# A change to a kernel

A Trainium2 kernel in Tile. Each change is traced through the code before it is run; then its result is given, and at the end why.

## The inputs

From the reference program:

~~~python
D_MODEL = 1024
BATCH = 1
SEQ = 256
DEPTH = 2
PLE_DIM = 256
N_EVEN = (DEPTH + 1) // 2
N_ODD = DEPTH // 2
DA_HEADS = 4
DA_HEAD_DIM = 64
DA_V_DIM = 2 * DA_HEAD_DIM
DA_QK_WIDTH = DA_HEADS * 2 * DA_HEAD_DIM
DA_WIDTH = DA_HEADS * DA_V_DIM
ROPE_THETA = 500000.0
ROT_DIM = DA_HEAD_DIM // 4
Q_BLOCK = 128
SC_WIDTH = 512
SC_WIDTH_CONV = 3
EVEN_IN_WIDTH = 3 * DA_QK_WIDTH // 2 * 2 // 2 * 0 + DA_QK_WIDTH * 2 + DA_WIDTH + 3 * SC_WIDTH
GM_WIDTH = D_MODEL
GM_GROUPS = 8
GM_GROUP_CH = GM_WIDTH // GM_GROUPS
GM_CHUNK = 128
D_FF = 2816
N_EXPERTS = 8
TOP_K = 2
MOE_BLOCK = 256
RMS_EPS = 1e-6
LN_EPS = 1e-5
kernel_name = "hybrid_diffattn_shortconv_gmlp_moe_ple"
_drawn_inputs = setup_inputs
def setup_inputs(seed: int = 0) -> dict:
    key = jax.random.key(seed)
    ks = list(jax.random.split(key, 40))
    cnt = [0]
    def nk():
        cnt[0] += 1
        return ks[cnt[0] - 1]
    def nrm(shape, scale):
        return scale * jax.random.normal(nk(), shape, jnp.float32)
    def gain(shape):
        return 1.0 + nrm(shape, 0.05)
    x = nrm((BATCH, SEQ, D_MODEL), 1.0)
    p = nrm((DEPTH, BATCH, SEQ, PLE_DIM), 1.0)
    positions = (jax.random.randint(nk(), (BATCH, 1), 0, 1024, jnp.int32)
                 + jnp.arange(SEQ, dtype=jnp.int32)[None, :])
    dsc = D_MODEL ** -0.5
    return {
        "x": x,
        "p": p,
        "positions": positions,
        "ln_mix": gain((DEPTH, D_MODEL)),
        "ln_ffn": gain((DEPTH, D_MODEL)),
        "ln_ple": gain((DEPTH, D_MODEL)),
        "a_w_in": nrm((N_EVEN, D_MODEL, EVEN_IN_WIDTH), dsc),
        "a_lambda": nrm((N_EVEN, 4, DA_HEAD_DIM), 0.1),
        "a_subln": gain((N_EVEN, DA_V_DIM)),
        "a_conv_w": nrm((N_EVEN, SC_WIDTH, SC_WIDTH_CONV), SC_WIDTH_CONV ** -0.5),
        "a_w_out": nrm((N_EVEN, DA_WIDTH + SC_WIDTH, D_MODEL), (DA_WIDTH + SC_WIDTH) ** -0.5),
        "ffn_w1": nrm((N_EVEN, D_MODEL, D_FF), dsc),
        "ffn_w3": nrm((N_EVEN, D_MODEL, D_FF), dsc),
        "ffn_w2": nrm((N_EVEN, D_FF, D_MODEL), D_FF ** -0.5),
        "c_w_in": nrm((N_ODD, D_MODEL, 2 * GM_WIDTH), dsc),
        "c_ln_g": gain((N_ODD, GM_WIDTH)),
        "c_ln_b": nrm((N_ODD, GM_WIDTH), 0.02),
        "c_w_s": nrm((N_ODD, GM_GROUPS, GM_CHUNK, GM_CHUNK), GM_CHUNK ** -0.5),
        "c_b_s": 1.0 + nrm((N_ODD, GM_GROUPS, GM_CHUNK), 0.1),
        "c_w_out": nrm((N_ODD, GM_WIDTH, D_MODEL), GM_WIDTH ** -0.5),
        "router_w": nrm((N_ODD, D_MODEL, N_EXPERTS), dsc),
        "moe_w1": nrm((N_ODD, N_EXPERTS, D_MODEL, D_FF), dsc),
        "moe_w3": nrm((N_ODD, N_EXPERTS, D_MODEL, D_FF), dsc),
        "moe_w2": nrm((N_ODD, N_EXPERTS, D_FF, D_MODEL), D_FF ** -0.5),
        "ple_gate": nrm((DEPTH, D_MODEL, D_MODEL), dsc),
        "ple_proj": nrm((DEPTH, PLE_DIM, D_MODEL), PLE_DIM ** -0.5),
        "final_norm": gain((D_MODEL,)),
    }
def setup_inputs(seed=0):
    import zlib
    import numpy as np
    out = dict(_drawn_inputs(seed))
    spreads = {}
    factors = {'ln_ple': 3.459, 'c_ln_b': 4.948, 'c_ln_g': 3.056}
    for name, (base, spread) in spreads.items():
        noise = np.random.default_rng([zlib.crc32(name.encode()), seed]).standard_normal(out[name].shape)
        drawn = base * np.exp(spread * noise) if base else spread * noise
        out[name] = jnp.asarray(drawn.astype(out[name].dtype))
    for name, factor in factors.items():
        out[name] = (out[name] * factor).astype(out[name].dtype)
    return out
~~~

## The kernel

This version passes the check below. Parts that the changes do not touch are left out, as marked.

~~~python
import math
from contextlib import ExitStack
import numpy as np
import concourse.bass as bass
import concourse.tile as tile
from concourse import mybir
# ... lines 7 to 12 stand in the diff
ALU = mybir.AluOpType
AX = mybir.AxisListType
PSUM = bass.MemoryType.PSUM
P = 128
D = 1024
F = 2816
NE = 8
CAP = 128
SLICES = [384] * 6 + [256] * 2
SOFF = [sum(SLICES[:i]) for i in range(len(SLICES))]
# ... lines 23 to 40 stand in the diff
        off = 0
        for n in lens:
            self.chunks.append((i, off, n))
            off += n
    def rows(self, units):
        total = sum(u[3] for u in units)
        room = total % RAWC or RAWC
        i = 0
        while i < len(units):
            j, n = i, 0
            while j < len(units) and n < room:
                n += units[j][3]
                j += 1
            assert n == room
            parts, off, a = [], 0, i
            while a < j:
                b = a + 1
                while b < j and units[b][0] is units[a][0] and units[b][2:] == units[a][2:] \
                        and units[b][1] == units[b - 1][1] + 1:
                    b += 1
                w, k, c0, n1 = units[a]
                src = w[k * P:(k + b - a) * P, c0:c0 + n1].rearrange("(k p) f -> p k f", p=P)
                parts.append((off, n1, b - a, src))
                off += n1 * (b - a)
                a = b
            r = room % CVC or CVC
            self.add(parts, [r] + [CVC] * ((room - r) // CVC))
            i, room = j, RAWC
    def slab(self, w, s):
# ... lines 70 to 91 stand in the diff
        self.n_conv += 1
        if self.n_conv == len(self.chunks) or self.chunks[self.n_conv][0] != ti:
            self.loaded.pop(0)
# ... lines 95 to 101 stand in the diff
        hi, lo, m = self.cur
        o = self.pos
        self.pos += n
        assert self.pos <= m
        return hi[:, o:o + n], lo[:, o:o + n]
@with_exitstack
def decoder_trunk(ctx: ExitStack, tc: tile.TileContext, x, p, positions, ln_mix, ln_ffn, ln_ple, a_w_in,
                  a_lambda, a_subln, a_conv_w, a_w_out, ffn_w1, ffn_w3, ffn_w2, c_w_in, c_ln_g, c_ln_b,
                  c_w_s, c_b_s, c_w_out, router_w, moe_w1, moe_w3, moe_w2, ple_gate, ple_proj, final_norm,
                  out, stop=None):
# ... lines 112 to 125 stand in the diff
            ring = fixed[name]
# ... lines 127 to 151 stand in the diff
    pp1, pg1 = ple_proj[1], ple_gate[1]
    st.rows([(pp0, k, 0, 1024) for k in range(2)])
    for s in range(NSL):
        st.slab(ffn_w1[0], s)
        st.slab(ffn_w3[0], s)
    w2f = ffn_w2[0]
    st.rows([(w2f, k, 0, 1024) for k in range(22)])
    st.rows([(pg0, k, 0, 1024) for k in range(8)])
    for c in (1024, 0):
        st.rows([(ci, k, c, 1024) for k in range(8)])
    st.rows([(co, k, 0, 1024) for k in range(8)])
    def w2rows(w, s):
        return [(w, SOFF[s] // P + j, 0, 1024) for j in range(SLICES[s] // P)]
    steps = [(e, s) for e in range(NE) for s in range(NSL)]
# ... lines 166 to 184 stand in the diff
    nc.sync.dma_start(lam_in, bcast(a_lambda, 256))
    subl = cst.tile([P, 1], F32, name="subl")
    nc.sync.dma_start(subl, a_subln.rearrange("o p -> p o"))
    cw = cst.tile([P, 4, 3], F32, name="cw")
    nc.sync.dma_start(cw, a_conv_w[0].rearrange("(j p) w -> p j w", p=P))
    rw = cst.tile([P, 8, NE], F32, name="rw")
    nc.sync.dma_start(rw, router_w[0].rearrange("(k p) e -> p k e", p=P))
    st.prefetch()
    jp = cst.tile([P, P], F32, name="jp")
    G.iota(jp, pattern=[[1, P]], base=0, channel_multiplier=-1, allow_small_or_imprecise_dtypes=True)
    iota = cst.tile([P, P], F32, name="iota")
    G.iota(iota, pattern=[[1, P]], base=0, channel_multiplier=0, allow_small_or_imprecise_dtypes=True)
    ident = cst.tile([P, P], F32, name="ident")
# ... lines 198 to 221 stand in the diff
        def lo(self, k, tb=None):
# ... lines 223 to 232 stand in the diff
            for j in range(4):
                c = (q * 4 + j) * P
                T.transpose(b[:, j * P:(j + 1) * P], src[:, c:c + P], ident)
            bv = b.rearrange("p (a c) -> p a c", a=4)
            hi = tr.h[q][:, :, tb * P:(tb + 1) * P]
            S.activation(hi, bv, AF.Copy)
            V.tensor_sub(tr.l[q][:, :, tb * P:(tb + 1) * P], bv, hi.bitcast(F32))
    def norm_T(g, name, keep=False):
        tr, kept = Tr(name), []
        for tb in range(2):
            hn = t4(name="hn")
# ... lines 244 to 247 left out
    def mm3(o, ah, al, bh, bl, first, last, **kw):
        T.matmul(o, ah, bh, start=first, stop=False, **kw)
        T.matmul(o, ah, bl, start=False, stop=False, **kw)
        T.matmul(o, al, bh, start=False, stop=last, **kw)
    def lin_tok(tr, ks, banks, first=0, last=0, done=None, hook=None):
# ... lines 253 to 256 left out
        for gi, grp in enumerate(groups):
            ws = [st.take(512) for _ in grp]
# ... lines 259 to 281 left out
        for tb in range(2):
# ... lines 283 to 293 left out
    V.tensor_scalar(kk, kk, MAGIC, None, op0=ALU.subtract)
# ... lines 295 to 297 left out
    for c in (c1, c2, c3):
        V.scalar_tensor_tensor(ang, kk, -c, ang, op0=ALU.mult, op1=ALU.add)
    V.tensor_scalar(ang, ang, 3.1415925, -3.1415925, op0=ALU.min, op1=ALU.max)
    sin = cst.tile([P, 2, 8], F32, name="sin")
    cos = cst.tile([P, 2, 8], F32, name="cos")
    S.activation(sin, ang, AF.Sin)
    S.activation(cos, ang, AF.Sin, scale=0.5)
    V.tensor_mul(cos, cos, cos)
    V.tensor_scalar(cos, cos, -2.0, 1.0, op0=ALU.mult, op1=ALU.add)
    lam = cst.tile([P, 1], F32, name="lam")
    ls = cst.tile([P, 2], F32, name="ls")
    junk = t4(name="junk")
    for i in range(2):
        V.scalar_tensor_tensor(junk[:, :64], lam_in[:, i * 128:i * 128 + 64], 1.0,
                               lam_in[:, i * 128 + 64:i * 128 + 128], op0=ALU.mult, op1=ALU.mult,
# ... lines 313 to 331 stand in the diff
            cb = cos[:, tb:tb + 1, :].to_broadcast([P, 16, 8])
            sb = sin[:, tb:tb + 1, :].to_broadcast([P, 16, 8])
            r = t4((P, 4, 16, 8), name="rope")
            t1, t2 = t[:, :, 0:8], t[:, :, 8:16]
            V.tensor_mul(r[:, 0], t1, cb)
# ... lines 337 to 341 left out
            yield
            for hf, dst in ((0, qT), (1, kT)):
                b = bank("qkT")
                for j in range(4):
                    c = hf * 512 + j * P
# ... lines 347 to 403 stand in the diff
        bv = b.rearrange("p (a c) -> p a c", a=4)
        hi = cat.h[0][:, :, qb * P:(qb + 1) * P]
# ... lines 406 to 440 stand in the diff
            V.tensor_scalar(cv[:, j], cg[:, j], cw[:, j, 2:3], None, op0=ALU.mult)
            V.scalar_tensor_tensor(cv[:, j, 1:], cg[:, j, :255], cw[:, j, 1:2], cv[:, j, 1:],
                                   op0=ALU.mult, op1=ALU.add)
            V.scalar_tensor_tensor(cv[:, j, 2:], cg[:, j, :254], cw[:, j, 0:1], cv[:, j, 2:],
                                   op0=ALU.mult, op1=ALU.add)
    def conv_out(i, b):
# ... lines 447 to 474 stand in the diff
            for j in range(2):
                T.transpose(b[:, j * 256 + tb * P:j * 256 + (tb + 1) * P], pt[:, tb, j * P:(j + 1) * P], ident)
        bv = b.rearrange("p (a c) -> p a c", a=2)
        S.activation(pT[0], bv, AF.Copy)
        V.tensor_sub(pT[1], bv, pT[0].bitcast(F32))
        bk = [[bank("pp") for _ in range(2)] for _ in range(2)]
        for k in range(2):
            for hf in range(2):
                wh, wl = st.take(512)
# ... lines 484 to 497 stand in the diff
                sl = slice(hf * 512, (hf + 1) * 512)
                S.activation(gt[:, sl], bk[tb][hf], AF.Sigmoid)
                V.tensor_mul(gt[:, sl], gt[:, sl], pps[tb][:, sl])
                V.tensor_add(h[:, tb, sl], h[:, tb, sl], gt[:, sl])
        lin_tok(hT, range(8), bk, 4, 6, done)
# ... lines 503 to 512 stand in the diff
        for bks in (ab, b3):
            for k in range(8):
                wh, wl = st.take(SLICES[s])
                feat_piece(hT, k, wh, wl, nb, bks, 0, k == 0, k == 7)
        gt = t4((P, 4, 256), name="sil")
        for i in range(len(ab)):
            n = min(2, nb - 2 * i)
            f0 = SOFF[s] // P + 2 * i
            sl = gt[:, 2 * i:2 * i + n].rearrange("p a c -> p (a c)")
            S.activation(sl, ab[i][:, :n * 256], AF.Silu)
            V.tensor_mul(sl, b3[i][:, :n * 256], sl)
            for j in range(n):
# ... lines 525 to 531 stand in the diff
    ple(g_ple0, pps)
# ... lines 533 to 567 stand in the diff
        vn.append(t)
    lin_tok(hT, range(8), bk, 4, 6, vdone)
    ub = [bank("up") for _ in range(4)]
    for k in range(8):
# ... lines 572 to 578 stand in the diff
    for i in range(4):
        b = bank("sgp")
        for j in range(2):
            gi = 2 * i + j
            for tb in range(2):
                T.matmul(b[:, j * 256 + tb * P:j * 256 + (tb + 1) * P], vn[tb][:, gi * P:(gi + 1) * P],
                         wsT[:, gi], start=j == 0 and tb == 0, stop=True, skip_group_check=True)
        tmp = t4((P, 2, 2, P), name="sgt")
        V.tensor_add(tmp, b.rearrange("p (a t c) -> p a t c", a=2, t=2),
                     bs[:, 2 * i:2 * i + 2][:, :, None, :].to_broadcast([P, 2, 2, P]))
        tv = tmp.rearrange("p a t c -> p a (t c)")
        V.tensor_mul(tv, tv, uT[i // 2][:, (i % 2) * 2:(i % 2) * 2 + 2])
        hi = sg.h[i // 2][:, (i % 2) * 2:(i % 2) * 2 + 2]
# ... lines 592 to 601 stand in the diff
    rank = cst.tile([P, 2, NE], F32, name="rank")
    for tb in range(2):
        t = t4(name="hnk")
        rms(tb, g_ffn1, t)
        hn.append(t)
        tT = t4((P, 8, P), name="hnT")
        for q in range(2):
            b = bank("tp")
            for j in range(4):
                c = (q * 4 + j) * P
                T.transpose(b[:, j * P:(j + 1) * P], t[:, c:c + P], ident)
            S.activation(tT[:, q * 4:q * 4 + 4].rearrange("p a c -> p (a c)"), b, AF.Copy)
        b = bank("lg")
        for k in range(8):
            T.matmul(b[:, :NE], tT[:, k], rw[:, k], start=k == 0, stop=k == 7)
        lg = sm(NE, name="lg")
        V.tensor_copy(lg, b[:, :NE])
# ... lines 619 to 636 left out
        V.scalar_tensor_tensor(Gt[:, tb], oh[:, NE:], g0[:, 1:2], Gt[:, tb], op0=ALU.mult, op1=ALU.add)
    b = bank("rk")
    T.matmul(b[:, 0:NE], before, A[:, 0], start=True, stop=True, skip_group_check=True)
    T.matmul(b[:, NE:2 * NE], before, A[:, 1], start=False, stop=False, skip_group_check=True)
    T.matmul(b[:, NE:2 * NE], ones, A[:, 0], start=False, stop=True, skip_group_check=True)
    T.matmul(b[:, 2 * NE:3 * NE], ones, A[:, 0], start=False, stop=False, skip_group_check=True)
    T.matmul(b[:, 2 * NE:3 * NE], ones, A[:, 1], start=False, stop=True, skip_group_check=True)
    V.tensor_scalar(rank, A, -1e4, 1e4, op0=ALU.mult, op1=ALU.add)
    V.tensor_add(rank.rearrange("p t e -> p (t e)"), b[:, 0:2 * NE], rank.rearrange("p t e -> p (t e)"))
    cnt = cst.tile([P, NE + 1], F32, name="cnt")
    V.tensor_copy(cnt[:, :NE], b[:, 2 * NE:3 * NE])
    V.reduce_max(cnt[:, NE:NE + 1], cnt[:, :NE], axis=AX.X)
    cnt_i = cst.tile([P, NE + 1], I32, name="cnt_i")
    V.tensor_copy(cnt_i, cnt)
    rank2 = cst.tile([P, 2, NE], F32, name="rank2")
    V.tensor_scalar(rank2, rank, -float(CAP), None, op0=ALU.add)
    def prep(e, rk):
# ... lines 654 to 660 stand in the diff
                k = q * 4 + j
                for tb in range(2):
                    T.matmul(b[:, j * P:(j + 1) * P], hn[tb][:, k * P:(k + 1) * P], so[:, tb],
                             start=j == 0 and tb == 0, stop=tb == 1, skip_group_check=True)
            hi = xh[:, q * 4:q * 4 + 4].rearrange("p a c -> p (a c)")
            S.activation(hi, b, AF.Copy)
            V.tensor_sub(xl[:, q * 4:q * 4 + 4].rearrange("p a c -> p (a c)"), b, hi.bitcast(F32))
        b = bank("gp")
        for tb in range(2):
            T.transpose(b[:, tb * P:(tb + 1) * P], so[:, tb], ident)
        for tb in range(2):
            T.matmul(b[:, 256:257], so[:, tb], Gt[:, tb, e:e + 1], start=False, stop=tb == 1,
                     skip_group_check=True)
        gs = ohp.tile([P, 256], F32R, tag="gs", name="gs")
        S.activation(gs, b[:, :256], AF.Copy)
        gg = ohp.tile([P, 1], F32, tag="gg", name="gg")
        V.tensor_copy(gg, b[:, 256:257])
        return dict(xh=xh, xl=xl, gs=gs, gg=gg, y=None)
    def up(c, s, stream):
# ... lines 680 to 691 stand in the diff
    def turn(g, s):
        n = SLICES[s]
# ... lines 694 to 700 stand in the diff
    def down(c, s, t, stream):
        if c["y"] is None:
            c["y"] = [bank("y") for _ in range(2)]
        nb = SLICES[s] // P
        for j in range(nb):
            for hf in range(2):
                wh, wl = stream.take(512)
# ... lines 708 to 714 stand in the diff
            V.scalar_tensor_tensor(c["yl"][:, sl], c["y"][hf], c["gg"], c["yh"][:, sl].bitcast(F32),
                                   op0=ALU.mult, op1=ALU.subtract)
    def combine(c):
        for tb in range(2):
            for hf in range(2):
                sl = slice(hf * 512, (hf + 1) * 512)
                b = bank("cb")
# ... lines 722 to 728 stand in the diff
            g = up(ctxs[e], s, stream)
            if done is not None:
                combine(done)
                done = None
            if prev is not None:
                pe, ps, pt = prev
                down(ctxs[pe], ps, pt, stream)
                if ps == NSL - 1:
# ... lines 737 to 762 stand in the diff
                experts(es, rank2, st2)
# ... lines 764 to 773 stand in the diff
        'a_w_out', 'ffn_w1', 'ffn_w3', 'ffn_w2', 'c_w_in', 'c_ln_g', 'c_ln_b', 'c_w_s', 'c_b_s', 'c_w_out',
        'router_w', 'moe_w1', 'moe_w3', 'moe_w2', 'ple_gate', 'ple_proj', 'final_norm']
_OUTS = [((1, 256, 1024), 'float32')]
def kernel(**inputs):
    import concourse.bacc as _bacc
    from concourse.bass_utils import run_bass_kernel_spmd as _run
    nc = _bacc.Bacc("TRN2", target_bir_lowering=False, num_devices=1)
    arrays, args = {}, []
    for name in _INS:
        a = np.ascontiguousarray(inputs[name])
        arrays[f"in_{name}_dram"] = a
        args.append(nc.dram_tensor(f"in_{name}_dram", a.shape, mybir.dt.from_np(a.dtype),
                                   kind="ExternalInput").ap())
    for i, (shape, dtype) in enumerate(_OUTS):
        args.append(nc.dram_tensor(f"out_{i}_dram", shape, mybir.dt.from_np(np.dtype(dtype)),
# ... lines 789 to 793 left out
~~~

## The check

Each version is built for the chip and then run in the instruction-level simulator with its race detector on. The run must end, and the outputs must be finite and agree with the reference within bounds. A version can fail by a data race, a semaphore race, a deadlock, NaN or inf, wrong values, a read of memory that it has not written, or a refusal by the build. The simulator fills memory that was never written with NaN and refuses most reads of bytes that still belong to an earlier tile. Tile gives a tile its slot at its first write; tiles of one tag take their slots in the order in which the code first writes them, while other ready work may be reordered; a deadlock over slots is found when the kernel is built. The race detector takes semaphore waits and drains, with what follows from them, as order. Queue order serves between TensorE's matmuls and transposes, except in the row-tile case below; on another engine it does not order a compute instruction's write after an earlier compute instruction's read, whatever the distance. It also counts as data races, when nothing orders them, two engines on one PSUM bank and 32-partition quadrant, reads included; two matmuls from different row tiles of one tiling mode into one bank and quadrant; and two Pool instructions in which different Q7 cores both read or both write the same 16 partitions, the cores being counted from each operand's start partition. A wait on an engine's compute instruction covers its earlier compute instructions. Most reads of SBUF or PSUM bytes last written under another tensor's name are refused, padding included.

## Change 1, to the kernel above

~~~diff
--- before.py
+++ after.py
@@ -7,6 +7,7 @@
 from concourse._compat import with_exitstack
 F32 = mybir.dt.float32
 F32R = mybir.dt.float32r
+BF = mybir.dt.bfloat16
 I32 = mybir.dt.int32
 U32 = mybir.dt.uint32
 AF = mybir.ActivationFunctionType
@@ -23,18 +24,15 @@
 NSL = len(SLICES)
 RAWC = 3072
 CVC = 1536
-MANUAL = False
-RAWB = 6
-CVB = 3
-T4B = 20
+RAWA, RAWB = 5, 3
+CVA, CVB = 3, 1
 class Stream:
-    def __init__(self, nc, raw_pool, cv_pool, depth, ring=None):
-        self.ring = ring
-        self.nc, self.rp, self.cp, self.depth = nc, raw_pool, cv_pool, depth
+    def __init__(self, nc, raws, cvs, ring=None):
+        self.nc, self.raws, self.cvs, self.ring = nc, raws, cvs, ring
         self.specs, self.loaded, self.n_load = [], [], 0
         self.chunks, self.ready, self.n_conv = [], [], 0
         self.cur, self.pos, self.n_use = None, 0, 0
-        self.limit = None
+        self.limit, self.base, self.n_spare = None, 0, 0
     def add(self, parts, lens):
         i = len(self.specs)
         self.specs.append(parts)
@@ -70,22 +68,34 @@
         n = SLICES[s]
         src = w[:, SOFF[s]:SOFF[s] + n].rearrange("(k p) f -> p k f", p=P)
         self.add([(0, n, 8, src)], [4 * n, 4 * n])
-    def prefetch(self):
-        while self.n_load < len(self.specs) and len(self.loaded) < self.depth:
+    def prefetch(self, most=99):
+        depth = sum(n for _, n in self.raws) if not self.ring else len(self.ring)
+        while self.n_load < len(self.specs) and len(self.loaded) < min(depth, most):
             if self.ring:
-                t = self.ring[self.n_load % len(self.ring)]
+                t = self.ring[self.n_load % depth]
             else:
-                t = self.rp.tile([P, RAWC], F32, tag="raw", name="raw")
+                q = (self.n_load - self.base) % depth
+                pool = self.raws[0][0] if q < self.raws[0][1] else self.raws[1][0]
+                t = pool.tile([P, RAWC], F32, tag="raw", name="raw")
             for off, w, m, src in self.specs[self.n_load]:
                 self.nc.sync.dma_start(t[:, off:off + w * m].rearrange("p (k f) -> p k f", k=m), src)
             self.loaded.append((self.n_load, t))
             self.n_load += 1
+    def spare(self):
+        n = len(self.loaded) + self.n_spare
+        depth = sum(n for _, n in self.raws)
+        q = (self.n_load + self.n_spare - self.base) % depth
+        assert n < depth and self.n_load == len(self.specs)
+        self.n_spare += 1
+        return (self.raws[0][0] if q < self.raws[0][1] else self.raws[1][0]).tile([P, RAWC], F32, tag="raw",
+                                                                                 name="raw")
     def _convert(self):
         ti, off, n = self.chunks[self.n_conv]
         idx, raw = self.loaded[0]
         assert idx == ti
-        hi = self.cp.tile([P, CVC], F32R, tag="whi", name="whi")
-        lo = self.cp.tile([P, CVC], F32R, tag="wlo", name="wlo")
+        cp = self.cvs[self.n_conv % len(self.cvs)]
+        hi = cp.tile([P, CVC], F32R, tag="whi", name="whi")
+        lo = cp.tile([P, CVC], F32R, tag="wlo", name="wlo")
         self.nc.scalar.activation(hi[:, :n], raw[:, off:off + n], AF.Copy)
         self.nc.vector.tensor_sub(lo[:, :n], raw[:, off:off + n], hi[:, :n].bitcast(F32))
         self.ready.append((hi, lo, n))
@@ -95,7 +105,7 @@
             self.prefetch()
     def take(self, n):
         if self.cur is None or self.pos == self.cur[2]:
-            while self.n_conv < min(self.limit or len(self.chunks), self.n_use + CVB):
+            while self.n_conv < min(self.limit or len(self.chunks), self.n_use + len(self.cvs)):
                 self._convert()
             self.cur, self.pos = self.ready.pop(0), 0
             self.n_use += 1
@@ -112,14 +122,16 @@
     nc = tc.nc
     V, S, T, G = nc.vector, nc.scalar, nc.tensor, nc.gpsimd
     cst = ctx.enter_context(tc.tile_pool(name="cst", bufs=1))
-    rawp = ctx.enter_context(tc.tile_pool(name="rawp", bufs=RAWB))
-    cvp = ctx.enter_context(tc.tile_pool(name="cvp", bufs=CVB))
-    t4p = ctx.enter_context(tc.tile_pool(name="t4p", bufs=T4B))
     smp = ctx.enter_context(tc.tile_pool(name="smp", bufs=4))
     ohp = ctx.enter_context(tc.tile_pool(name="ohp", bufs=2))
-    psp = ctx.enter_context(tc.tile_pool(name="psp", bufs=8, space=PSUM))
-    if MANUAL:
-        ctx.enter_context(tc.manual_schedule())
+    psp = ctx.enter_context(tc.tile_pool(name="psp", bufs=4, space=PSUM))
+    rawp = ctx.enter_context(tc.tile_pool(name="rawp", bufs=RAWA))
+    cvp = ctx.enter_context(tc.tile_pool(name="cvp", bufs=CVA))
+    t4p = ctx.enter_context(tc.tile_pool(name="t4p", bufs=6))
+    scope = ExitStack()
+    ctx.enter_context(scope)
+    cvp2 = scope.enter_context(tc.tile_pool(name="cvp2", bufs=CVB))
+    big = [scope.enter_context(tc.tile_pool(name="t4b", bufs=14))]
     fixed = {}
     def t4(shape=(P, 1024), dt=F32, name="t4"):
         if name in fixed:
@@ -127,25 +139,30 @@
             ring.append(ring.pop(0))
             return ring[-1]
         return t4p.tile(list(shape), dt, tag="t4", name=name)
-    def bank(name="bank"):
-        return psp.tile([P, 512], F32, tag="bank", name=name)
+    def tb4(shape=(P, 1024), dt=F32, name="tb4"):
+        if name in fixed:
+            return t4(shape, dt, name)
+        return big[0].tile(list(shape), dt, tag="tb4", name=name)
+    def bank(name="bank", g="B"):
+        return psp.tile([P, 512], F32, tag="bank" + g, name=name)
     def sm(n=1, dt=F32, name="s"):
         return smp.tile([P, n], dt, tag=f"s{n}{dt}", name=name)
     def bcast(src, n, off=0):
         return bass.AP(tensor=src.tensor, offset=src.offset + off, ap=[[0, P], [1, n]])
     h = cst.tile([P, 2, D], F32, name="h")
     xs = x[0].rearrange("(t p) d -> p t d", p=P)
-    for tb in range(2):
-        nc.sync.dma_start(h[:, tb], xs[:, tb])
-    def gain(src, i):
+    def gain(src, i, eng=nc.gpsimd):
         t = t4(name="gain")
-        nc.sync.dma_start(t, bcast(src, D, i * D))
+        eng.dma_start(t, bcast(src, D, i * D))
         return t
-    g_mix0 = gain(ln_mix, 0)
-    st = Stream(nc, rawp, cvp, RAWB)
+    nc.sync.dma_start(h[:, 0], xs[:, 0])
+    g_mix0 = gain(ln_mix, 0, nc.sync)
+    nc.sync.dma_start(h[:, 1], xs[:, 1])
+    st = Stream(nc, [(rawp, RAWA)], [cvp] * CVA + [cvp2] * CVB)
     wi = a_w_in[0]
     CQK, CV, CB, CC, CH = 0, 1024, 1536, 2048, 2560
-    st.rows([(wi, k, CQK, 1024) for k in range(8)] + [(wi, k, c, 512) for c in (CV, CC, CH, CB) for k in range(8)])
+    st.rows([(wi, 0, CQK, 1024)])
+    st.rows([(wi, k, CQK, 1024) for k in range(1, 8)] + [(wi, k, c, 512) for c in (CV, CC, CH, CB) for k in range(8)])
     wo = a_w_out[0]
     st.rows([(wo, k, 0, 1024) for k in (4, 5, 6, 7, 0, 1, 2, 3)])
     pp0, pg0, ci, co = ple_proj[0], ple_gate[0], c_w_in[0], c_w_out[0]
@@ -166,19 +183,23 @@
     m1 = [moe_w1[0, e] for e in range(NE)]
     m3 = [moe_w3[0, e] for e in range(NE)]
     m2 = [moe_w2[0, e] for e in range(NE)]
-    def add_steps(stream, steps):
+    def add_steps(stream, steps, extra=None):
         prev = None
         for e, s in steps:
             stream.slab(m1[e], s)
             stream.slab(m3[e], s)
             if prev is not None:
                 stream.rows(w2rows(m2[prev[0]], prev[1]))
+            if extra and (e, s) == extra[0]:
+                stream.rows(extra[1])
             prev = (e, s)
         stream.rows(w2rows(m2[prev[0]], prev[1]))
-    add_steps(st, steps)
+    moe_tile, moe_chunk = len(st.specs), len(st.chunks)
+    at_pp1 = (NE - 1, 3)
+    add_steps(st, steps, (at_pp1, [(pp1, k, 0, 1024) for k in range(2)]))
     st.limit = len(st.chunks)
-    st.rows([(pp1, k, 0, 1024) for k in range(2)])
     st.rows([(pg1, k, 0, 1024) for k in range(8)])
+    st.prefetch(2)
     pos_i = cst.tile([P, 2], I32, name="pos_i")
     nc.sync.dma_start(pos_i, positions.rearrange("o (t p) -> p (o t)", p=P))
     lam_in = cst.tile([P, 256], F32, name="lam_in")
@@ -198,24 +219,26 @@
     V.tensor_scalar(ident, jp, 0.0, None, op0=ALU.is_equal)
     before = cst.tile([P, P], F32, name="before")
     V.tensor_scalar(before, jp, 0.0, None, op0=ALU.is_gt)
-    maskneg = cst.tile([P, P], F32, name="maskneg")
-    V.tensor_scalar(maskneg, jp, 0.0, -1e30, op0=ALU.is_gt, op1=ALU.mult)
+    identb = cst.tile([P, P], BF, name="identb")
+    V.tensor_scalar(identb, jp, 0.0, None, op0=ALU.is_equal)
+    maskb = cst.tile([P, P], BF, name="maskb")
+    V.tensor_scalar(maskb, jp, 0.0, -1e30, op0=ALU.is_gt, op1=ALU.mult)
     ones = cst.tile([P, P], F32, name="ones")
     V.memset(ones, 1.0)
     mhalf = cst.tile([P, 4], F32, name="mhalf")
     V.memset(mhalf, -0.5)
-    def rstd_of(ss, n, eps, m=1):
+    def rstd_of(ms, eps, m=1):
         v = sm(m, name="var")
-        V.tensor_scalar(v, ss, 1.0 / n, eps, op0=ALU.mult, op1=ALU.add)
+        G.tensor_scalar(v, ms, eps, None, op0=ALU.add)
         r = sm(m, name="rstd")
         G.tensor_tensor(r, v, mhalf[:, :m], op=ALU.pow)
         return r
-    def split_t4(shape, name):
-        return t4(shape, F32R, name + "h"), t4(shape, F32R, name + "l")
     class Tr:
-        def __init__(self, name, nb=8):
-            self.h = [t4((P, 4, 256), F32R, name + "h") for _ in range((nb + 3) // 4)]
-            self.l = [t4((P, 4, 256), F32R, name + "l") for _ in range((nb + 3) // 4)]
+        def __init__(self, name, nb=8, small=0):
+            nt = (nb + 3) // 4
+            al = [tb4] * (nt - small) + [t4] * small
+            self.h = [f((P, 4, 256), F32R, name + "h") for f in al]
+            self.l = [f((P, 4, 256), F32R, name + "l") for f in al]
         def hi(self, k, tb=None):
             a = self.h[k // 4][:, k % 4]
             return a if tb is None else a[:, tb * P:(tb + 1) * P]
@@ -223,10 +246,12 @@
             a = self.l[k // 4][:, k % 4]
             return a if tb is None else a[:, tb * P:(tb + 1) * P]
     def rms(tb, g, dst):
-        ss = sm(name="ss")
-        S.activation(dst, h[:, tb], AF.Square, accum_out=ss)
-        r = rstd_of(ss, D, 1e-6)
-        V.scalar_tensor_tensor(dst, h[:, tb], r, g, op0=ALU.mult, op1=ALU.mult)
+        ms = sm(name="ms")
+        S.activation(dst, h[:, tb], AF.Square, scale=D ** -0.5, accum_out=ms)
+        r = rstd_of(ms, 1e-6)
+        for hf in range(2):
+            sl = slice(hf * 512, (hf + 1) * 512)
+            V.scalar_tensor_tensor(dst[:, sl], h[:, tb, sl], r, g[:, sl], op0=ALU.mult, op1=ALU.mult)
     def transpose_split(tr, src, tb, nblk=8):
         for q in range(nblk // 4):
             b = bank("tp")
@@ -313,19 +338,20 @@
                                accum_out=ls[:, i:i + 1])
     S.activation(ls, ls, AF.Exp)
     V.tensor_sub(lam, ls[:, 0:1], ls[:, 1:2])
+    nlam = cst.tile([P, 1], F32, name="nlam")
     lam_init = 0.8 - 0.6 * math.exp(0.0)
-    V.tensor_scalar(lam, lam, lam_init, None, op0=ALU.add)
+    V.tensor_scalar(nlam, lam, lam_init, -1.0, op0=ALU.add, op1=ALU.mult)
     V.tensor_scalar(subl, subl, 1.0 - lam_init, None, op0=ALU.mult)
     cat = Tr("cat")
-    qk = [t4(name="qk") for _ in range(2)]
-    vv = t4((P, 2, 512), name="v")
-    bk = [[bank("qkp") for _ in range(2)] for _ in range(2)]
+    qk = [tb4(name="qk") for _ in range(2)]
+    vv = tb4((P, 2, 512), name="v")
+    bk = [[bank("qkp", "A") for _ in range(2)] for _ in range(2)]
     lin_tok(hT, range(8), bk, 4, 6)
     for tb in range(2):
         for hf in range(2):
-            S.activation(qk[tb][:, hf * 512:(hf + 1) * 512], bk[tb][hf], AF.Copy)
-    qT = t4((P, 4, 256), name="qT")
-    kT = t4((P, 4, 256), name="kT")
+            S.activation(qk[tb][:, hf * 512:(hf + 1) * 512], bk[tb][hf], AF.Copy, scale=0.125 if hf == 0 else 1.0)
+    qT = tb4((P, 4, 256), name="qT")
+    kT = tb4((P, 4, 256), name="kT")
     def attn_pre():
         for tb in range(2):
             t = qk[tb].rearrange("p (g d) -> p g d", d=64)
@@ -347,57 +373,51 @@
                     T.transpose(b[:, j * P:(j + 1) * P], qk[tb][:, c:c + P], ident)
                 S.activation(dst[:, :, tb * P:(tb + 1) * P], b.rearrange("p (a c) -> p a c", a=4), AF.Copy)
             yield
-    W = {}
-    def attn_scores():
-        for qb in range(2):
-            n = (qb + 1) * P
-            for hd in range(4):
-                sc = [bank("sc") for _ in range(2)]
-                for c in range(2):
-                    T.matmul(sc[c][:, :n], qT[c * 64:(c + 1) * 64, hd, qb * P:(qb + 1) * P],
-                             kT[c * 64:(c + 1) * 64, hd, :n], start=True, stop=True)
-                mx = sm(2, name="mx")
-                su = sm(2, name="su")
-                e = t4((P, 4, 256), name="e")
-                for c in range(2):
-                    dg = sc[c][:, qb * P:n]
-                    V.tensor_add(dg, dg, maskneg)
-                    V.reduce_max(mx[:, c:c + 1], sc[c][:, :n], axis=AX.X)
-                V.tensor_scalar(mx, mx, -0.125, None, op0=ALU.mult)
-                for c in range(2):
-                    S.activation(e[:, c, :n], sc[c][:, :n], AF.Exp, bias=mx[:, c:c + 1], scale=0.125,
-                                 accum_out=su[:, c:c + 1])
-                V.reciprocal(su, su)
-                lr = sm(name="lr")
-                V.tensor_mul(lr, lam, su[:, 1:2])
-                V.tensor_scalar(e[:, 1, :n], e[:, 1, :n], lr, None, op0=ALU.mult)
-                V.scalar_tensor_tensor(e[:, 2, :n], e[:, 0, :n], su[:, 0:1], e[:, 1, :n],
-                                       op0=ALU.mult, op1=ALU.subtract)
-                W[qb, hd] = e
-                yield
-                if hd % 2:
-                    for hh in (hd - 1, hd):
-                        b = bank("wT")
-                        for kb in range(qb + 1):
-                            T.transpose(b[:, kb * P:(kb + 1) * P], W[qb, hh][:, 2, kb * P:(kb + 1) * P], ident)
-                        S.activation(W[qb, hh][:, 3, :n], b[:, :n], AF.Copy)
-                    yield
+    wT = [tb4((P, 4, 256), name="wTs") for _ in range(2)]
+    sums = [cst.tile([P, 2, 4], F32, name=f"sums{i}") for i in range(2)]
+    def attn_unit(qb, hd):
+        n = (qb + 1) * P
+        sc = [bank("sc") for _ in range(2)]
+        for c in range(2):
+            T.matmul(sc[c][:, qb * P:n], identb, maskb, start=True, stop=False, skip_group_check=True)
+            T.matmul(sc[c][:, :n], qT[c * 64:(c + 1) * 64, hd, qb * P:(qb + 1) * P],
+                     kT[c * 64:(c + 1) * 64, hd, :n], start=False, stop=True, skip_group_check=True)
+        nm = sm(2, name="nm")
+        su = sums[qb][:, :, hd:hd + 1]
+        e = t4((P, 3, 256), name="e")
+        for c in range(2):
+            V.tensor_reduce(nm[:, c:c + 1], sc[c][:, :n], axis=AX.X, op=ALU.max, negate=True)
+        for c in range(2):
+            S.activation(e[:, c, :n], sc[c][:, :n], AF.Exp, bias=nm[:, c:c + 1], accum_out=su[:, c])
+        lr = sm(2, name="lr")
+        V.reciprocal(lr[:, 0:1], su[:, 1])
+        V.scalar_tensor_tensor(lr[:, 1:2], su[:, 0], nlam, lr[:, 0:1], op0=ALU.mult, op1=ALU.mult)
+        V.scalar_tensor_tensor(e[:, 2, :n], e[:, 1, :n], lr[:, 1:2], e[:, 0, :n], op0=ALU.mult, op1=ALU.add)
+        b = bank("wT")
+        for kb in range(qb + 1):
+            T.transpose(b[:, kb * P:(kb + 1) * P], e[:, 2, kb * P:(kb + 1) * P], ident)
+        S.activation(wT[qb][:, hd, :n], b[:, :n], AF.Copy)
     def attn_pv(qb):
         o = bank("pv")
         for hd in range(4):
             for kb in range(qb + 1):
-                T.matmul(o[:, hd * P:(hd + 1) * P], W[qb, hd][:, 3, kb * P:(kb + 1) * P],
+                T.matmul(o[:, hd * P:(hd + 1) * P], wT[qb][:, hd, kb * P:(kb + 1) * P],
                          vv[:, kb, hd * P:(hd + 1) * P], start=hd == 0 and kb == 0, stop=kb == qb,
                          skip_group_check=True)
-        yield
-        ss = sm(4, name="ss4")
+        r0 = sm(4, name="r0")
+        V.reciprocal(r0, sums[qb][:, 0])
+        rn = sm(4, name="rn")
+        V.tensor_scalar(rn, r0, P ** -0.5, None, op0=ALU.mult)
+        ms = sm(4, name="ms4")
         ot = t4(name="ot")
         for hd in range(4):
-            S.activation(ot[:, 512:512 + P], o[:, hd * P:(hd + 1) * P], AF.Square, accum_out=ss[:, hd:hd + 1])
-        r = rstd_of(ss, P, 1e-6, 4)
+            S.activation(ot[:, 512:512 + P], o[:, hd * P:(hd + 1) * P], AF.Square, scale=rn[:, hd:hd + 1],
+                         accum_out=ms[:, hd:hd + 1])
+        r = rstd_of(ms, 1e-6, 4)
+        G.tensor_mul(r, r, r0)
         for hd in range(4):
-            S.activation(ot[:, hd * P:(hd + 1) * P], o[:, hd * P:(hd + 1) * P], AF.Copy, scale=r[:, hd:hd + 1])
-        yield
+            V.tensor_scalar(ot[:, hd * P:(hd + 1) * P], o[:, hd * P:(hd + 1) * P], r[:, hd:hd + 1], None,
+                            op0=ALU.mult)
         b = bank("oT")
         for hd in range(4):
             T.transpose(b[:, hd * P:(hd + 1) * P], ot[:, hd * P:(hd + 1) * P], ident)
@@ -406,35 +426,40 @@
         S.activation(hi, bv, AF.Copy, scale=subl)
         V.scalar_tensor_tensor(cat.l[0][:, :, qb * P:(qb + 1) * P], bv, subl, hi.bitcast(F32),
                                op0=ALU.mult, op1=ALU.subtract)
-        yield
     def attn():
         yield from attn_pre()
-        yield from attn_scores()
+        for qb in range(2):
+            for hd in range(4):
+                attn_unit(qb, hd)
+                yield
+        for qb in range(2):
+            attn_pv(qb)
+            yield
     ag = attn()
     def hook():
         next(ag, None)
-    vb = [bank("vp") for _ in range(2)]
+    vb = [bank("vp", "A") for _ in range(2)]
     for k in range(8):
         wh, wl = st.take(512)
         for tb in range(2):
             mm3(vb[tb], hT.hi(k, tb), hT.lo(k, tb), wh, wl, k == 0, k == 7)
-        if k >= 4:
+        if k % 2:
             hook()
     for tb in range(2):
         S.activation(vv[:, tb], vb[tb], AF.Copy)
-    def feat512(evac, hk):
-        bks = [bank("fp") for _ in range(2)]
+    def feat512(evac):
+        bks = [bank("fp", "A") for _ in range(2)]
         for k in range(8):
             wh, wl = st.take(512)
             feat_piece(hT, k, wh, wl, 4, bks, 0, k == 0, k == 7)
             if k % 2:
-                hk()
+                hook()
         for i in range(2):
             evac(i, bks[i])
     def half(t, i):
         return t[:, 2 * i:2 * i + 2].rearrange("p a c -> p (a c)")
-    cg = t4((P, 4, 256), name="cg")
-    cv = t4((P, 4, 256), name="cv")
+    cg = tb4((P, 4, 256), name="cg")
+    cv = tb4((P, 4, 256), name="cv")
     def conv_in(i, b):
         V.tensor_mul(half(cg, i), b, half(cg, i))
         for j in (2 * i, 2 * i + 1):
@@ -447,28 +472,21 @@
         V.tensor_mul(half(cv, i), b, half(cv, i))
         S.activation(half(cat.h[1], i), half(cv, i), AF.Copy)
         V.tensor_sub(half(cat.l[1], i), half(cv, i), half(cat.h[1], i).bitcast(F32))
-    feat512(lambda i, b: S.activation(half(cg, i), b, AF.Copy), hook)
-    feat512(conv_in, hook)
+    feat512(lambda i, b: S.activation(half(cg, i), b, AF.Copy))
+    feat512(conv_in)
+    feat512(conv_out)
     for _ in ag:
         pass
-    pvs = [attn_pv(0), attn_pv(1)]
-    def hook2():
-        for g in pvs:
-            next(g, None)
-    feat512(conv_out, hook2)
-    for g in pvs:
-        for _ in g:
-            pass
     g_ffn0 = gain(ln_ffn, 0)
-    bk = [[bank("op") for _ in range(2)] for _ in range(2)]
+    bk = [[bank("op", "A") for _ in range(2)] for _ in range(2)]
     lin_tok(cat, (4, 5, 6, 7, 0, 1, 2, 3), bk, 0, 6, residual(bk))
     if stop == "mix0":
         return finish()
-    def load_p(i):
-        pt = t4((P, 2, 256), name="pin")
-        nc.sync.dma_start(pt, p[i, 0].rearrange("(t p) d -> p t d", p=P))
+    def load_p(i, alloc=t4):
+        pt = alloc((P, 2, 256), name="pin")
+        nc.gpsimd.dma_start(pt, p[i, 0].rearrange("(t p) d -> p t d", p=P))
         return pt
-    def ple_p(pt):
+    def ple_p(pt, pool=None):
         pT = [t4((P, 2, 256), F32R, "pTh"), t4((P, 2, 256), F32R, "pTl")]
         b = bank("pT")
         for tb in range(2):
@@ -484,14 +502,14 @@
                 for tb in range(2):
                     mm3(bk[tb][hf], pT[0][:, k, tb * P:(tb + 1) * P], pT[1][:, k, tb * P:(tb + 1) * P],
                         wh, wl, k == 0, k == 1)
-        pps = [t4(name="pps") for _ in range(2)]
+        pps = [pool.tile([P, 1024], F32, tag="pps", name="pps") if pool else t4(name="pps") for _ in range(2)]
         for tb in range(2):
             for hf in range(2):
                 S.activation(pps[tb][:, hf * 512:(hf + 1) * 512], bk[tb][hf], AF.Copy)
         return pps
     def ple(g, pps):
         hT = norm_T(g, "hT")
-        bk = [[bank("pg") for _ in range(2)] for _ in range(2)]
+        bk = [[bank("pg", "A") for _ in range(2)] for _ in range(2)]
         def done(tb):
             gt = t4(name="gate")
             for hf in range(2):
@@ -503,10 +521,10 @@
     pin = load_p(0)
     hT = norm_T(g_ffn0, "hT")
     pps = ple_p(pin)
-    gT = Tr("gT", 22)
+    gT = Tr("gT", 22, 1)
     for s in range(NSL):
         nb = SLICES[s] // P
-        ab = [bank("ap") for _ in range(2)]
+        ab = [bank("ap", "A") for _ in range(2)]
         b3 = [bank("b3p") for _ in range(2)] if nb == 3 else [bank("b3p")]
         if nb == 2:
             ab = ab[:1]
@@ -525,7 +543,7 @@
                 S.activation(gT.hi(f0 + j), gt[:, 2 * i + j], AF.Copy)
                 V.tensor_sub(gT.lo(f0 + j), gt[:, 2 * i + j], gT.hi(f0 + j).bitcast(F32))
     g_ple0 = gain(ln_ple, 0)
-    bk = [[bank("f2") for _ in range(2)] for _ in range(2)]
+    bk = [[bank("f2", "A") for _ in range(2)] for _ in range(2)]
     lin_tok(gT, range(22), bk, 0, 6, residual(bk))
     if stop == "ffn0":
         return finish()
@@ -533,35 +551,37 @@
     if stop == "ple0":
         return finish()
     g_mix1 = gain(ln_mix, 1)
-    ws = t4((P, 8, P), name="ws")
-    nc.sync.dma_start(ws, c_w_s[0].rearrange("g t s -> t g s"))
-    bs = t4((P, 8, P), name="bs")
-    nc.sync.dma_start(bs, bcast(c_b_s, 1024).rearrange("p (g t) -> p g t", g=8))
+    ws = tb4((P, 8, P), name="ws")
+    nc.gpsimd.dma_start(ws, c_w_s[0].rearrange("g t s -> t g s"))
+    bs = tb4((P, 8, P), name="bs")
+    nc.gpsimd.dma_start(bs, bcast(c_b_s, 1024).rearrange("p (g t) -> p g t", g=8))
     g_ln = gain(c_ln_g, 0)
     b_ln = gain(c_ln_b, 0)
     G.affine_select(ws, ws, pattern=[[0, 8], [-1, P]], compare_op=ALU.is_ge, fill=0.0, base=0,
                     channel_multiplier=1)
-    wsT = t4((P, 8, P), name="wsT")
+    wsT = tb4((P, 8, P), name="wsT")
     for q in range(2):
         b = bank("wsT")
         for j in range(4):
             T.transpose(b[:, j * P:(j + 1) * P], ws[:, q * 4 + j], ident)
         S.activation(wsT[:, q * 4:q * 4 + 4].rearrange("p a c -> p (a c)"), b, AF.Copy)
     hT = norm_T(g_mix1, "hT")
-    bk = [[bank("vvp") for _ in range(2)] for _ in range(2)]
+    bk = [[bank("vvp", "A") for _ in range(2)] for _ in range(2)]
     vn = []
     def vdone(tb):
-        t = t4(name="vvn")
+        t = tb4(name="vvn")
         s2 = sm(2, name="s2")
         for hf in range(2):
             S.activation(t[:, hf * 512:(hf + 1) * 512], bk[tb][hf], AF.Gelu, accum_out=s2[:, hf:hf + 1])
         nmu = sm(name="nmu")
         V.tensor_add(nmu, s2[:, 0:1], s2[:, 1:2])
         V.tensor_scalar(nmu, nmu, -1.0 / D, None, op0=ALU.mult)
+        nms = sm(name="nms")
+        V.tensor_scalar(nms, nmu, D ** -0.5, None, op0=ALU.mult)
         ss = sm(name="ssv")
         junk = t4(name="junk")
-        S.activation(junk, t, AF.Square, bias=nmu, accum_out=ss)
-        r = rstd_of(ss, D, 1e-5)
+        S.activation(junk, t, AF.Square, bias=nms, scale=D ** -0.5, accum_out=ss)
+        r = rstd_of(ss, 1e-5)
         V.tensor_scalar(t, t, nmu, r, op0=ALU.add, op1=ALU.mult)
         V.tensor_mul(t, t, g_ln)
         V.tensor_add(t, t, b_ln)
@@ -572,7 +592,7 @@
         for hf in range(2):
             wh, wl = st.take(512)
             feat_piece(hT, k, wh, wl, 4, ub[hf * 2:hf * 2 + 2], 0, k == 0, k == 7)
-    uT = [t4((P, 4, 256), name="uT") for _ in range(2)]
+    uT = [tb4((P, 4, 256), name="uT") for _ in range(2)]
     for i in range(4):
         S.activation(uT[i // 2][:, (i % 2) * 2:(i % 2) * 2 + 2].rearrange("p a c -> p (a c)"), ub[i], AF.Gelu)
     sg = Tr("sg")
@@ -592,10 +612,17 @@
         S.activation(hi, tv, AF.Copy)
         V.tensor_sub(sg.l[i // 2][:, (i % 2) * 2:(i % 2) * 2 + 2], tv, hi.bitcast(F32))
     g_ffn1 = gain(ln_ffn, 1)
-    bk = [[bank("cop") for _ in range(2)] for _ in range(2)]
+    bk = [[bank("cop", "A") for _ in range(2)] for _ in range(2)]
     lin_tok(sg, range(8), bk, 0, 6, residual(bk))
     if stop == "mix1":
         return finish()
+    scope.close()
+    big[0] = ctx.enter_context(tc.tile_pool(name="t4m", bufs=6))
+    ppp = ctx.enter_context(tc.tile_pool(name="ppp", bufs=2))
+    rawp2 = ctx.enter_context(tc.tile_pool(name="rawp2", bufs=RAWB))
+    st.raws, st.cvs, st.base = [(rawp, RAWA), (rawp2, RAWB)], [cvp] * CVA, moe_tile
+    assert st.n_use == len(st.chunks[:moe_chunk])
+    st.prefetch()
     hn = []
     A = cst.tile([P, 2, NE], F32, name="A")
     Gt = cst.tile([P, 2, NE], F32, name="Gt")
@@ -654,7 +681,7 @@
         so = ohp.tile([P, 2, P], F32, tag="so", name="so")
         for tb in range(2):
             V.tensor_scalar(so[:, tb], iota, rk[:, tb, e:e + 1], None, op0=ALU.is_equal)
-        xh, xl = split_t4((P, 8, P), "xg")
+        xh, xl = t4((P, 8, P), F32R, "xgh"), t4((P, 8, P), F32R, "xgl")
         for q in range(2):
             b = bank("xgp")
             for j in range(4):
@@ -680,12 +707,12 @@
         n = SLICES[s]
         r = []
         for nm in ("a", "b"):
-            o = bank(nm)
+            o = bank(nm, "A")
             for k in range(8):
                 wh, wl = stream.take(n)
                 mm3(o[:, :n], c["xh"][:, k], c["xl"][:, k], wh, wl, k == 0, k == 7)
             r.append(o)
-        g = t4((P, 2, 512), name="g")
+        g = tb4((P, 2, 512), name="g")
         S.activation(g[:, 0, :n], r[0][:, :n], AF.Silu)
         V.tensor_mul(g[:, 1, :n], r[1][:, :n], g[:, 0, :n])
         return g
@@ -694,7 +721,7 @@
         b = bank("gTp")
         for j in range(n // P):
             T.transpose(b[:, j * P:(j + 1) * P], g[:, 1, j * P:(j + 1) * P], ident)
-        t = t4((P, 2, 512), F32R, name="gTe")
+        t = tb4((P, 2, 512), F32R, name="gTe")
         S.activation(t[:, 0, :n], b[:, :n], AF.Copy)
         V.tensor_sub(t[:, 1, :n], b[:, :n], t[:, 0, :n].bitcast(F32))
         return t
@@ -708,7 +735,7 @@
                 mm3(c["y"][hf], t[:, 0, j * P:(j + 1) * P], t[:, 1, j * P:(j + 1) * P], wh, wl,
                     s == 0 and j == 0, s == NSL - 1 and j == nb - 1)
     def yevac(c):
-        c["yh"], c["yl"] = split_t4((P, 1024), "y")
+        c["yh"], c["yl"] = t4((P, 1024), F32R, "yh"), t4((P, 1024), F32R, "yl")
         for hf in range(2):
             sl = slice(hf * 512, (hf + 1) * 512)
             S.activation(c["yh"][:, sl], c["y"][hf], AF.Copy, scale=c["gg"])
@@ -722,7 +749,7 @@
                 T.matmul(b, c["gs"][:, tb * P:(tb + 1) * P], c["yh"][:, sl], start=True, stop=False)
                 T.matmul(b, c["gs"][:, tb * P:(tb + 1) * P], c["yl"][:, sl], start=False, stop=True)
                 V.tensor_add(h[:, tb, sl], b, h[:, tb, sl])
-    def experts(steps, rk, stream):
+    def experts(steps, rk, stream, extra=None):
         ctxs, prev, done = {steps[0][0]: prep(steps[0][0], rk)}, None, None
         last = steps[-1][0]
         for e, s in steps:
@@ -737,26 +764,30 @@
                     yevac(ctxs[pe])
                     done = ctxs.pop(pe)
             t = turn(g, s)
-            if s == 5 and e != last:
+            if s == NSL - 1 and e != last:
                 ctxs[e + 1] = prep(e + 1, rk)
+            if extra and (e, s) == at_pp1:
+                extra()
             prev = (e, s, t)
         pe, ps, pt = prev
         down(ctxs[pe], ps, pt, stream)
         yevac(ctxs[pe])
         combine(ctxs[pe])
-    experts(steps, rank, st)
+    pin1 = load_p(1, tb4)
+    pps1 = []
+    experts(steps, rank, st, lambda: pps1.extend(ple_p(pin1, ppp)))
     if stop == "moe":
         return finish()
     cmax = nc.values_load(cnt_i[0:1, NE:NE + 1], min_val=0, max_val=256)
-    raws = [rawp.tile([P, RAWC], F32, tag="raw", name="raw") for _ in range(2)]
-    fixed.update({k: [t4(sh, dt, k) for _ in range(n)] for k, sh, dt, n in (
+    raws = [st.spare() for _ in range(2)]
+    fixed.update({k: [(tb4 if n == 2 else t4)(sh, dt, k) for _ in range(n)] for k, sh, dt, n in (
         ("xgh", (P, 8, P), F32R, 1), ("xgl", (P, 8, P), F32R, 1), ("g", (P, 2, 512), F32, 2),
         ("gTe", (P, 2, 512), F32R, 2), ("yh", (P, 1024), F32R, 1), ("yl", (P, 1024), F32R, 1))})
     with tc.If(cmax > CAP):
         for e in range(NE):
             ce = nc.values_load(cnt_i[0:1, e:e + 1], min_val=0, max_val=256)
             with tc.If(ce > CAP):
-                st2 = Stream(nc, rawp, cvp, 2, raws)
+                st2 = Stream(nc, [], [cvp] * CVA, raws)
                 es = [(e, s) for s in range(NSL)]
                 add_steps(st2, es)
                 st2.prefetch()
@@ -764,10 +795,10 @@
     fixed.clear()
     st.limit = None
     g_ple1 = gain(ln_ple, 1)
-    ple(g_ple1, ple_p(load_p(1)))
+    ple(g_ple1, pps1)
     g_fin = gain(final_norm, 0)
     for tb in range(2):
-        o = t4(name="o")
+        o = tb4(name="o")
         rms(tb, g_fin, o)
         nc.sync.dma_start(out[0].rearrange("(t p) d -> p t d", p=P)[:, tb], o)
 _INS = ['x', 'p', 'positions', 'ln_mix', 'ln_ffn', 'ln_ple', 'a_w_in', 'a_lambda', 'a_subln', 'a_conv_w',
~~~

### Trace

1. The hunks in order.
- BF is added. The buffer constants become RAWA/RAWB = 5/3 and CVA/CVB = 3/1.
- Stream takes lists of pools. `prefetch`, `spare`, `_convert` and `take` follow them.
- Pools: `psp` goes from 8 slots of tag "bank" to `bufs=4` for each of tags "bankA" and "bankB". `t4p` shrinks to 6. `cvp2` and `t4b` (14) live in a scope.
- DMA: the gains other than `g_mix0`, and `p`, `ws` and `bs`, move to the gpsimd queue. The x load is split around `g_mix0`, and the first stream tile is split off.
- `add_steps` gains `extra`, which puts the pp1 rows at step (7, 3).
- Mask: `identb` and `maskb` are bf16, and the mask enters through the PE. `rstd_of` and `rms` get the mean by scale.
- Attention: `attn_unit` and an unnormalised `attn_pv`; q is scaled by 0.125; `nlam` is new.
- Bank groups: qkp, vp, fp, op, pg, ap, f2, vvp, cop and the experts' a/b move to "A". All other banks stay on the default "B".
- `vdone` gains `nms`. `scope.close()` is followed by `t4m`, `ppp` and `rawp2`.
- `experts` calls `extra()` at (7, 3), and `prep` moves to s == NSL-1. The tail uses `spare` and `pps1`.

2. Space. The old large pools hold 6×12 + 3×12 + 20×4 = 188 KiB per partition. The first phase now holds 5×12 + 3×12 + 6×4 + 12 + 14×4 = 188 KiB. After the scope closes it is 60 + 36 + 24 + 24 (t4m) + 8 (ppp) + 36 (rawp2) = 188 KiB. In `cst`, two 256-byte bf16 tiles replace `maskneg` (512 bytes); `nlam` and two `sums` tiles add about 96 bytes. The full total cannot be formed because constants are left out, but the growth is tiny. PSUM is 4 + 4 = 8 banks, which is all of them.

3. Mask through the PE. `T.matmul(sc[c][:, qb * P:n], identb, maskb, start=True, ...)` clears the bank's bits and writes the diagonal block. The second matmul has `start=False` over `:n`. The Trainium skill on PSUM says such a matmul adds where the bit is set and overwrites where it is clear. For qb=1, columns 0..127 are overwritten and 128..255 are added. `maskb` is `(j-p > 0) * -1e30`, which is finite in bf16, and 0 × -1e30 gives -0. Each bank gets one 64-row tile and one full-height matmul, so two row tiles of one tiling mode never meet in it. Sound.

4. Attention algebra. `lr[:, 1:2]` = su0·(−λ)/su1, so `e[:, 2]` = e0 − λ·(su0/su1)·e1, which is su0 times the old weight. `attn_pv` squares with `rn` = r0/√128, so `ms` is the mean square of the normalised output, and `G.tensor_mul(r, r, r0)` restores the scale. `sums[qb][:, 0]` is [P, 4] and all four heads are written before `attn_pv(qb)` runs. The 0.125 on q passes through RoPE linearly. Values agree.

5. Small tiles: does tag s4 with 4 slots lock up? `attn_pv` first-writes r0, rn, ms4, var and rstd, which is five, and r0 lives until `G.tensor_mul(r, r, r0)`. Slots come from a free pool. The old FFN confirms this, since `hT` stayed live while more than 20 later t4 tiles were first written. `rn` is free after the four Squares and `ms4` after `var`, so rstd gets a slot. `vdone` (nmu, nms, ssv, var, rstd) is freed the same way by `nms`. No lock.

6. Banks before the experts. A: qkp takes 4, then vp and fp take 2 each after the evacuations. B: `attn_unit` takes sc 2 plus wT 1. In the first `ple_p`, pT takes 1 and pp takes 4, and the last pp waits only for pT's two readers. FFN: ap takes 2 on A and b3p 2 on B. `up` takes four on B after the tp banks drain. All of these free themselves in code order.

7. Banks inside `experts`. A: each `up` takes two, double-buffered. B: `c["y"] = [bank("y") for _ in range(2)]` is taken at the expert's first `down`, which runs in the s=1 trip. It accumulates until the matmul with `s == NSL - 1`. So from s=1 until `yevac`, two of the four B slots are held. A middle trip adds gTp (1): 3 of 4. `prep(e + 1)` adds xgp and gp in turn: at most 4. These fit.

8. The new call. What is live on B when `extra()` runs at (7, 3)? The trip's order is `up(7,3)`, `down(7,2)`, `turn(7,3)`, `extra()`. The y pair of expert 7 has contributions from s = 0, 1 and 2, with s = 3..7 still to come. Two B slots are held. `turn(7,3)`'s gTp frees after its two readers, leaving two slots free.

9. `ple_p(pin1, ppp)` follows. `b = bank("pT")` takes a B slot and frees once pT[0] and pT[1] are made. Then `bk = [[bank("pp") for _ in range(2)] for _ in range(2)]` asks for four banks of default group "B"; no hunk moves this line to "A". The loop is `for k in range(2): for hf in range(2): wh, wl = st.take(512)`, then `for tb`, with `mm3(bk[tb][hf], ..., k == 0, k == 1)`.
By hand, k=0, hf=0 first-writes pp[0][0] and pp[1][0], filling B: 2 y + 2 pp = 4. At k=0, hf=1, pp[0][1] needs a fifth slot. The pp banks are evacuated only by the `pps` activations after both k.

10. Could a y bank be freed first by reordering? `yevac` of expert 7 needs `down` for s = 3..7. `down(7,3)` uses `turn(7,3)`, already made, but `down(7,4)` needs `turn(7,4)`, whose `b = bank("gTp")` is also tag bankB and is first written after pp[0][1] and pp[1][1] in the code. Tiles of one tag get their first writes in code order, so gTp cannot pass the blocked pp bank. The chain would close if pp[0][1] waits for y: y waits for `turn(7,4)`, and that waits behind pp[0][1]. The four slots of group A do not help, because a tag owns its own slots. The loop (7, 3) is traced unconditionally, so every schedule meets this cycle.

11. Does the weight stream agree with that call? `add_steps` appends the rows after slabs (7,3) and the w2 rows of (7,2), matching `up`, `down`, `extra`. The rows are 2 × 1024 = 2048 wide, giving chunks of 512 and 1536 that serve four takes. The order is right, so no assertion stops the trace before scheduling.

12. Other remaining places. For t4 during `extra`, hn 2 + xg 2 + pTh and pTl 2 = 6 of 6, which fits. For t4m, pin1 takes 1 and g and gTe rotate in the other five. `pps` has its own pool of 2. `rms` on Pool works on SBUF only, as the skill requires of that engine.

13. Weighing: numerics, mask, small tiles and SBUF close. The certain fault is the demand for six banks of tag "bankB" where four exist, at step (7, 3). Slot deadlocks are found when the kernel is built, so the forecast is a deadlock at build, before any value is computed.

Verdict before the run: it deadlocks (chance of passing: 4 in 100).

### Result

The version passed the check.

## Why change 1 passed

A near version deadlocked:

~~~text
DeadlockException: Deadlock detected!
Tile so_7568 (needed by I-7569, InstTensorScalarPtr from kernel.py::682) is waiting for a slot of tag 'so' (without tag= or offset=, a tile's tag is its name) of pool 'ohp' (bufs=2); all of that tag's slots are held by so_5748, so_6658.
Tile yl_4970 (needed by I-4972, InstTensorScalarPtr from kernel.py::741) is waiting for a slot of tag 't4' of pool 't4p' (bufs=6); all of that tag's slots are held by hnk_3855, hnk_3907, pin_3974, xgh_4841, xgl_4842, yh_4969.
Tile cb_5063 (needed by I-5064, InstMatmult from kernel.py::748) is waiting for a slot of tag 'bankB' of pool 'psp' (bufs=4); all of that tag's slots are held by cb_5055, cb_5059, y_4161, y_4162.
[cut]
~~~

From that version to this one (the hunks that bear on the fault; 2 others are left out):

~~~diff
--- before.py
+++ after.py
@@ -482,6 +483,6 @@
     if stop == "mix0":
         return finish()
-    def load_p(i):
-        pt = t4((P, 2, 256), name="pin")
+    def load_p(i, alloc=t4):
+        pt = alloc((P, 2, 256), name="pin")
         nc.gpsimd.dma_start(pt, p[i, 0].rearrange("(t p) d -> p t d", p=P))
         return pt
@@ -773,5 +774,5 @@
         yevac(ctxs[pe])
         combine(ctxs[pe])
-    pin1 = load_p(1)
+    pin1 = load_p(1, tb4)
     pps1 = []
     experts(steps, rank, st, lambda: pps1.extend(ple_p(pin1, ppp)))
@@ -780,5 +781,5 @@
     cmax = nc.values_load(cnt_i[0:1, NE:NE + 1], min_val=0, max_val=256)
     raws = [st.spare() for _ in range(2)]
-    fixed.update({k: [t4(sh, dt, k) for _ in range(n)] for k, sh, dt, n in (
+    fixed.update({k: [(tb4 if n == 2 else t4)(sh, dt, k) for _ in range(n)] for k, sh, dt, n in (
         ("xgh", (P, 8, P), F32R, 1), ("xgl", (P, 8, P), F32R, 1), ("g", (P, 2, 512), F32, 2),
         ("gTe", (P, 2, 512), F32R, 2), ("yh", (P, 1024), F32R, 1), ("yl", (P, 1024), F32R, 1))})
~~~

The deciding place is tag "t4", six slots, at an expert's hand-over. `prep(e + 1, rk)` runs at `s == NSL - 1`, before the next trip's `down` and `yevac`. Live then are hn twice, the next expert's xgh and xgl, and this expert's yh and yl: six of six. `pin1 = load_p(1, tb4)` keeps a seventh out, since pin1 lives until `ple_p` at (7, 3). In t4m, pin1 takes one of six slots and leaves five for g and gTe.

The near version wrote `pin1 = load_p(1)`. Its message lists hnk twice, pin, xgh, xgl and yh as holders, with yl waiting. xgh and xgl need the next expert's `up`, and yl must exist before `combine`; the waits on 'so' and 'bankB' are likely consequences.

`(tb4 if n == 2 else t4)` prevents another shortage: eight fixed tiles plus two hn would need ten t4 slots; now six, and four in tb4. That one is not run separately. The deciding rule, slots held until the last accessor, comes from the message and Tile.

The bankB demand at (7, 3) did not stop the build. Neither the message nor the printed lines show how it was scheduled.

On a chip. No chip run of this version is shown, and a pass in the simulator leaves that open.

The trace in hindsight. Step 10 went wrong. From `bk = [[bank("pp") for _ in range(2)] for _ in range(2)]`, step 10 concluded "every schedule meets this cycle". Two y and four pp on four slots do stand in the printed lines, but they need not be live together, and the run refutes the conclusion. The order of first writes that step 10 used is the check's own rule; what fails is that pp[0][1] must wait for y: other ready work may be reordered, so the k=1, hf=0 matmuls and the `pps` activations of pp[0][0] and pp[1][0] can go ahead while pp[0][1] waits, and free two slots.

Step 12 put pin1 in t4m but counted t4 only during `extra`. It skipped the equal peak at `yevac`, where xgh, xgl, yh, yl and two hn fill all six, and it never counted the `fixed.update` tiles. Walking `prep(e + 1, rk)`, then `yevac`, then `combine` would have shown that `load_p(1, tb4)` is what makes it fit. Step 13's forecast falls with step 10.

To carry over. When a change shrinks a shared tag and moves a long-lived load, count that tag's live tiles at each hand-over (here `prep` of the next expert before `yevac` of this one), including preallocated tiles.
